# A change to a kernel

A Trainium2 kernel in raw Bass. Each change is traced through the code before it is run; then its result is given, and at the end why.

## The inputs

From the reference program:

~~~python
D_MODEL = 1024
BATCH = 1
SEQ = 256
DEPTH = 2
GRID_W = 64
CTX_LEN = 256
D_MIX = D_MODEL
CONF_W = D_MIX // 4
SCONV_W = D_MIX // 4
LRU_W = D_MIX // 2
MIX_HEAD_DIM = 64
MIX_HEADS = D_MIX // MIX_HEAD_DIM
CONF_K = 31
SCONV_K = 3
LRU_CONV_K = 4
CONF_PAD = ((CONF_K - 1) // 2, (CONF_K - 1) // 2)
SCONV_PAD = ((SCONV_K - 1) // 2, (SCONV_K - 1) // 2)
LRU_PAD = (LRU_CONV_K // 2, LRU_CONV_K - 1 - LRU_CONV_K // 2)
LRU_HEAD_DIM = 64
LRU_HEADS = LRU_W // LRU_HEAD_DIM
LRU_C = 8.0
D_FF = ((8 * D_MODEL // 3 + 127) // 128) * 128
N_EXPERTS = 8
TOP_K = 2
N_DENSE = (DEPTH + 1) // 2
N_MOE = DEPTH // 2
EPS = 1e-6
SPLITS = (CONF_W, 2 * CONF_W, 2 * CONF_W + SCONV_W, 2 * CONF_W + 2 * SCONV_W,
          2 * CONF_W + 3 * SCONV_W, 2 * CONF_W + 3 * SCONV_W + LRU_W)
W_IN_COLS = 2 * CONF_W + 3 * SCONV_W + 2 * LRU_W
C_X_START = SPLITS[4]
C_X_END = SPLITS[5]
kernel_name = 'hybrid_conformer_shortconv_rglru_moe_dit'
~~~

The reference program's inputs, by name, type and shape:

~~~text
x: float32 [1, 256, 1024]
c: float32 [1, 1024]
ctx: float32 [1, 256, 1024]
c_ctx: float32 [1024]
w_mod: float32 [2, 1024, 6144]
b_mod: float32 [2, 6144]
g_norm1: float32 [2, 1024]
g_norm2: float32 [2, 1024]
w_in: float32 [2, 1024, 2304]
conf_w: float32 [2, 31, 256]
conf_b: float32 [2, 256]
conf_ln_g: float32 [2, 256]
conf_ln_b: float32 [2, 256]
sconv_w: float32 [2, 3, 256]
lru_conv_w: float32 [2, 4, 512]
lru_conv_b: float32 [2, 512]
lru_wa: float32 [2, 2, 8, 64, 64]
lru_ba: float32 [2, 2, 512]
lru_wx: float32 [2, 2, 8, 64, 64]
lru_bx: float32 [2, 2, 512]
lru_lam: float32 [2, 2, 512]
g_mix: float32 [2, 1024]
w_out: float32 [2, 1024, 1024]
ffn_w1: float32 [1, 1024, 2816]
ffn_w3: float32 [1, 1024, 2816]
ffn_w2: float32 [1, 2816, 1024]
router_w: float32 [1, 1024, 8]
router_b: float32 [1, 8]
moe_w1: float32 [1, 8, 1024, 2816]
moe_w3: float32 [1, 8, 1024, 2816]
moe_w2: float32 [1, 8, 2816, 1024]
g_final: float32 [1024]
~~~

## The kernel

This version passes the check below. Parts that the changes do not touch are left out, as marked.

~~~python
import concourse.bass as bass
from concourse import mybir
from contextlib import ExitStack
F32 = mybir.dt.float32
F32R = mybir.dt.float32r
I32 = mybir.dt.int32
U32 = mybir.dt.uint32
ALU = mybir.AluOpType
ACT = mybir.ActivationFunctionType
AXX = mybir.AxisListType.X
P = 128
D = 1024
KD = D // P
NC = 256
NX = 256
T = NC + NX
GRID = 64
ROWS = NX // GRID
DFF = 2816
KF = DFF // P
KG = KF // 2
# ... lines 22 to 28 stand in the diff
CONF_PAD = CONF_K // 2
CW = 2048
RAW = 5
SPL = 3
WIN_ORDER = [0, 1, 4, 3, 2, 5, 6, 7, 8]
NWIN, NWOUT = 9, 4
UP, DOWN = 2 * KF // 2, KF // 2
PER_EXPERT = UP + DOWN
# ... lines 37 to 39 left out
E_SLOT = [s for n in (5, 5, 4, 5, 5, 4, 5) for s in range(n)]
assert len(E_SLOT) == PER_EXPERT and max(E_SLOT) < RAW
GATHER = UP + 4
UPC = [(m, 2 * q, 2, 1024 * g, 1024) for g in range(2) for m in range(2) for q in range(4)]
# ... lines 44 to 46 left out
W1_FIRST, W3_FIRST = (0, 8, 16), (4, 12, 19)
# ... lines 48 to 50 left out
SEL_AT, PICK_AT = 5, UP
# ... lines 52 to 59 left out
def parts_at(where, j):
    return [p for p in where if where[p] == j]
# ... lines 62 to 81 left out
]):
    _t, _rows = table(_parts)
    for _name, _row, _k in _t:
# ... lines 85 to 90 stand in the diff
    def __call__(self, *name):
        self.n += 1
        if name and not self.again:
            assert name not in self.marks
            self.marks[name] = self.n
        return 1
SPLIT = [("w_in", 0, c) for c in WIN_ORDER] + [("w_out", 0, c) for c in range(NWOUT)]
# ... lines 98 to 109 left out
def schedule():
    chunks = [("x", 0), ("x", 1)] + [("mod", 0, j) for j in range(NORM1)] + SPLIT[:SPL]
# ... lines 112 to 116 left out
POS = {c: n for n, c in enumerate(CHUNKS)}
def width(c):
    return KG * P if c[0] == "down" else CW
def program(nc, a, out, known, marks):
    def at(*name):
        return known[name] if known else 1
    ctx = ExitStack()
    with ctx:
        def sem(name):
            return ctx.enter_context(nc.semaphore(name))
        cursor = [-(-nc.sbuf_base // 64) * 64]
        def sb(name, shape, dt=F32):
            size = 4
            for s in shape[1:]:
                size *= s
            t = nc.alloc_sbuf_tensor_at(name, shape, dt, offset=cursor[0])
            cursor[0] += -(-size // 32) * 32
            return t
        ident = sb("ident", [P, P])
        ones_d = sb("ones_d", [P, P])
        ones_h = sb("ones_h", [P, KD, HEADS])
        eps = sb("eps", [P, 1])
# ... lines 139 to 148 left out
        raw = sb("raw", [P, RAW, CW])
# ... lines 150 to 155 left out
        rs = sb("rs", [P, T])
# ... lines 157 to 165 left out
        sp_ = sb("sp_", [P, 2, NC + 2 + NX + 2 * GRID])
        y = sb("y", [P, KD, T])
        assert cursor[0] <= nc.sbuf_usable_end, cursor[0]
        cursor[0] = area
# ... lines 170 to 173 left out
        cursor[0] = rest
        rows_sb = sb("rows_sb", [P, 4, P])
        cursor[0] = rest
        f_hi = sb("f_hi", [P, KG, T], F32R)
        f_lo = sb("f_lo", [P, KG, T], F32R)
        cursor[0] = area
        hT = sb("hT", [P, KD, NX])
        ht_hi = sb("ht_hi", [P, 2, D], F32R)
        ht_lo = sb("ht_lo", [P, 2, D], F32R)
        sel = sb("sel", [P, 2, CAP], F32R)
        selT = sb("selT", [P, NX], F32R)
        hc_hi = sb("hc_hi", [P, KD, CAP], F32R)
# ... lines 186 to 191 stand in the diff
        y_lo = sb("y_lo", [P, D], F32R)
        rw = sb("rw", [P, KD, NE])
        rb = sb("rb", [1, NE])
# ... lines 195 to 202 left out
        comb = sb("comb", [P, 2, TURNS])
        pos = sb("pos", [P, 2, TURNS])
        pos1 = sb("pos1", [P, 2, 1])
        cw1 = sb("cw1", [P, 2, 1])
        warm = sb("warm", [P, 1])
        slot_w = sb("slot_w", [P, 1])
        full = sb("full", [P, NE])
        rev = sb("rev", [P, NE])
        again = sb("again", [P, 2, 8])
        again_i = sb("again_i", [P, 2, 8], I32)
        key = sb("key", [P, NE])
        skey = sb("skey", [P, NE])
        thr = sb("thr", [P, NE])
# ... lines 216 to 223 stand in the diff
        assert cursor[0] <= nc.sbuf_usable_end, cursor[0]
        cursor[0] = gates_at
        one = sb("one", [1, P])
        before = sb("before", [P, P])
        all1 = sb("all1", [P, P])
        iota_s = sb("iota_s", [P, CAP])
# ... lines 230 to 232 left out
        hidx = sb("hidx", [P, 256])
        gsx = sb("gsx", [P, 256])
        y_x = sb("y_x", [P, 256])
# ... lines 236 to 241 stand in the diff
        fo = sb("fo", [P, 2, D])
        bank = [ctx.enter_context(nc.psum_tensor(f"bank{i}", [P, 512], F32)) for i in range(8)]
        MOD, STAT = bank[6], bank[7]
        pe_done, act_done, dve_done, pool_done = sem("pe_done"), sem("act_done"), sem("dve_done"), sem("pool_done")
        table_in, gate_in, rout_in, stored = sem("table_in"), sem("gate_in"), sem("rout_in"), sem("stored")
        raw_in = [sem(f"raw_in{s}") for s in range(RAW)]
# ... lines 248 to 253 stand in the diff
            arrived[c] = level[n % RAW]
        e_arrived, e_level = [], [0] * RAW
        for j in range(PER_EXPERT):
            e_level[E_SLOT[j]] += 16
            e_arrived.append(e_level[E_SLOT[j]])
# ... lines 259 to 289 left out
                w = a["ffn_w2"][0].rearrange("(k p) c -> p k c", p=P)
                return w[:, KG * l:KG * l + KG, P * c[2]:P * c[2] + P]
            return (a["ctx"] if l == 0 else a["x"])[0].rearrange("(t p) c -> p t c", p=P)
# ... lines 293 to 300 stand in the diff
            return STAT[:, 0:256] if j % 2 else MOD[:, 256:512]
        def evacuated(c):
# ... lines 303 to 318 left out
        def _(sp):
            def load(c):
                n = POS[c]
                slot = raw[:, n % RAW, :]
                if n >= RAW:
                    sp.wait_ge(free_sem(CHUNKS[n - RAW]), at(*free_name(CHUNKS[n - RAW])))
                if c[0] == "up":
                    dst = slot.rearrange("p (k w c) -> p k w c", k=KD, w=2)
                    f = P * (KG * c[1] + c[2])
                    for w, name in enumerate(("ffn_w1", "ffn_w3")):
                        src = a[name][0].rearrange("(k p) c -> p k c", p=P)[:, :, f:f + P]
# ... lines 330 to 334 left out
            def gate_weights(l):
                for w, name in enumerate(("lru_wa", "lru_wx")):
                    for d in range(2):
                        src = a[name][l, d].rearrange("(t u) i j -> u i t j", u=2)
                        for u in range(2):
                            half = slice(64 * u, 64 * u + 64)
                            sp.dma_start(G[half, 8 * d + 4 * w:8 * d + 4 * w + 4, half], src[u])\
                              .then_inc(gate_in, 16)
            for n, (parts, _, _) in enumerate(TABLES):
                for name, row, rows in parts:
                    src = a[name]
# ... lines 346 to 351 left out
            sp.wait_ge(pool_done, at("G_zero"))
            gate_weights(0)
            for c in CHUNKS[2 + NORM1:]:
                if c == ("up", 0, 5):
# ... lines 356 to 374 stand in the diff
                before = max([i for i in range(j) if E_SLOT[i] == E_SLOT[j]], default=None)
                if before is None:
                    sp.wait_ge(dve_done, at("e_lo", last[E_SLOT[j]]) - K + shift)
                elif before < SPL:
                    sp.wait_ge(dve_done, at("next_lo", before) - K + shift)
                else:
                    sp.wait_ge(dve_done, at("e_lo", before) + shift)
                if top:
                    sp.wait_ge(x_pe, at("x_mm", last[E_SLOT[j]] if before is None else before))
# ... lines 384 to 390 stand in the diff
                sp.wait_ge(free_sem(c), at(*free_name(c)))
            sp.wait_ge(pe_done, at("mm", ORD[("w_out", 1, NWOUT - 1)]))
            sp.dma_start(rw[:, :, :], a["router_w"][0].rearrange("(k p) e -> p k e", p=P)).then_inc(rout_in, 16)
            sp.dma_start(rb[:, :], a["router_b"]).then_inc(rout_in, 16)
# ... lines 395 to 423 stand in the diff
        @block.gpsimd
        def _(pool):
            def own():
                if pool_n.n:
                    pool.wait_ge(pool_done, pool_n.n)
            for m, v in ((ident, 0.0), (ones_d, 1.0 / D), (eps, EPS)):
                own()
                nc.gpsimd.memset(m[:, :], v).then_inc(pool_done, pool_n())
            own()
            nc.gpsimd.affine_select(out=ident[:, :], in_=ident[:, :], compare_op=ALU.not_equal, fill=1.0, base=0,
                                    pattern=[[-1, P]], channel_multiplier=1).then_inc(pool_done, pool_n("ident"))
# ... lines 435 to 478 left out
            nc.gpsimd.iota(iota_e[:, :], pattern=[[1, NE]], base=0, channel_multiplier=0,
                           allow_small_or_imprecise_dtypes=True).then_inc(pool_done, pool_n())
            own()
            nc.gpsimd.affine_select(out=before[:, :], in_=before[:, :], compare_op=ALU.is_gt, fill=0.0, base=0,
                                    pattern=[[1, P]], channel_multiplier=-1).then_inc(pool_done, pool_n("routing"))
            own()
            nc.gpsimd.memset(thr[:, :], 8.0 * (CAP + 1) - 0.5).then_inc(pool_done, pool_n())
            own()
            nc.gpsimd.memset(cap[:, :], float(CAP)).then_inc(pool_done, pool_n())
            own()
# ... lines 489 to 494 stand in the diff
                own()
                nc.gpsimd.memset(gm[XCAP * g:XCAP * g + XCAP, g:g + 1], 1.0).then_inc(pool_done, pool_n())
                own()
                nc.gpsimd.iota(iota_x[:, XCAP * g:XCAP * g + XCAP], pattern=[[1, XCAP]], base=CAP, channel_multiplier=0,
                               allow_small_or_imprecise_dtypes=True)\
                    .then_inc(pool_done, pool_n(*(("caps",) if g == XGROUP - 1 else ())))
            for nothing in (y_hi, y_lo, selT):
                own()
                nc.gpsimd.memset(nothing[:, :].bitcast(F32), 0.0).then_inc(pool_done, pool_n(*(("no_y",) if nothing is selT else ())))
        @block.tensor
        def _(pe):
            def mm(dst, lhsT, rhs, first, last):
                return nc.tensor.matmul(dst, lhsT, rhs, start=first, stop=last)
# ... lines 508 to 537 left out
            def modulation(l, j):
                c = ("mod", l, j)
                slot = POS[c] % RAW
# ... lines 541 to 688 left out
            def back(d0, done, count, name, top=False):
                for d in range(d0, d0 + 4):
                    dst = bank[BACK[d // 2]][:, 256 * (d % 2):256 * (d % 2) + 256]
                    mm(dst, y_hi[:, P * d:P * d + P], selT[:, :], True, False)
                    i = mm(dst, y_lo[:, P * d:P * d + P], selT[:, :], False, not top)
                    if top:
                        i = mm(dst, y_x[:, P * (d % 2):P * (d % 2) + P], selTx[:, d // 2, :], False, True)
                i.then_inc(done, count(name, d0 // 4))
            def x_mm(j):
                slot = raw[:, E_SLOT[j], :]
                pe.wait_ge(exp_in[E_SLOT[j]], e_arrived[j])
                if j < UP:
                    m, k0, nk, c0, nc_ = UPC[j]
                    bw = 256 if nc_ == 1024 else P
                    col = P if nc_ == 256 else 0
# ... lines 704 to 712 left out
                else:
                    for kk in range(2):
                        k = 2 * (j - UP) + kk
                        u, place = x_place(k)
# ... lines 717 to 722 left out
            def x_turn(n, b):
# ... lines 724 to 726 left out
                for t in range(2):
                    i = nc.tensor.transpose(bank[b][:, P * t:P * t + P], hidx[:, P * t:P * t + P], ident[:, :])
                i.then_inc(x_pe, xpe_n("x_turn", n))
            def x_sel():
                for t in range(2):
                    mm(bank[7][:, 256:257], sel_x[:, t, :].bitcast(F32), cw1[:, t, :], t == 0, t == 1)
# ... lines 733 to 738 stand in the diff
                    for n, (src, t) in enumerate([(ht_hi, 0), (ht_hi, 1), (ht_lo, 0), (ht_lo, 1)]):
                        i = mm(bank[Y_X][:, XCAP * k:XCAP * k + XCAP], src[:, t, P * k:P * k + P],
                               sel_x[:, t, 0:XCAP], n == 0, n == 3)
                i.then_inc(x_pe, xpe_n("x_gather"))
            def expert(turn_no, top=False, top_back=False):
                de, ae = turn_no * Kd, turn_no * Ka
                def turn(p):
# ... lines 746 to 759 left out
                def up(j):
                    m, k0, nk, c0, nc_ = UPC[j]
# ... lines 762 to 805 left out
                for j in range(UP, PER_EXPERT):
# ... lines 807 to 830 left out
                    if j == GATHER + 1:
                        gather("next_gather", 1)
            pe.wait_ge(dve_done, at("first_sel"))
# ... lines 834 to 841 stand in the diff
            expert(0, top=True)
            marks[("per_expert", "pe")] = pe_n.n - n0
# ... lines 844 to 864 stand in the diff
                    pe.wait_ge(fin_dve, at("fin_y", d))
                    i = nc.tensor.transpose(bank[2 * t + d // 4][:, P * (d % 4):P * (d % 4) + P],
                                            fy[:, d, P * t:P * t + P], ident[:, :])
                i.then_inc(fin_pe, fpe_n("fin_turn", t))
        @block.scalar
        def _(act):
# ... lines 871 to 890 left out
            def h_high(l, w, which, dst, name):
                for d in range(KD):
                    act.wait_ge(dve_done, at("t", l, w, d))
                    for s in which:
                        shift = modT[:, l, 8 * (0 if w == 1 else 3) + d, s:s + 1]
# ... lines 896 to 1061 left out
            def expert(turn_no, top=False):
                pp, de = turn_no * Kp, turn_no * Kd
                act.wait_ge(act_done, at("table") - Ka + turn_no * Ka)
                nc.scalar.activation(warm[:, :], eps[:, :], ACT.Silu).then_inc(act_done, act_n("table"))
                def hd_high(p):
                    n = part_cols(p) // P
                    act.wait_ge(pe_done, at("e_turn", p) + pp)
                    nc.scalar.activation(hd_hi[:, 4 * p:4 * p + n, :],
                                         bank[6 + p % 2][:, 0:n * P].rearrange("p (k c) -> p k c", c=CAP), ACT.Copy)\
                        .then_inc(act_done, act_n("e_hd_hi", p))
                for j in range(PER_EXPERT):
                    n = j + SPL
                    act.wait_ge(pe_done, at("e_mm", j) + pp)
                    if j == PER_EXPERT - 1:
                        act.wait_ge(dve_done, at("e_slot_w") + de)
                        for half in range(2):
                            nc.scalar.activation(y_hi[:, 512 * half:512 * half + 512], bank[4 + half][:, :], ACT.Copy,
                                                 scale=slot_w[:, :]).then_inc(act_done, act_n("e_y_hi", half))
                    if n < PER_EXPERT:
                        e_hi(n, pp, turn_no * e_level[E_SLOT[n]], "e_hi")
                    else:
                        n -= PER_EXPERT
                        e_hi(n, pp, (turn_no + 1) * e_level[E_SLOT[n]], "next_hi")
                    if j == SEL_AT:
                        act.wait_ge(pe_done, at("e_turned") + pp)
                        nc.scalar.activation(selT[:, :], bank[6][:, 0:NX], ACT.Copy)\
                            .then_inc(act_done, act_n("e_selT"))
                    for p in parts_at(TURN_AT, j - 1):
                        hd_high(p)
                    for p in parts_at(SILU_AT, j):
                        if p >= 2:
                            act.wait_ge(dve_done, at("e_hid", p - 2) + de)
                        nc.scalar.activation(gs[:, p % 2, 0:part_cols(p)], bank[p % 2][:, 0:part_cols(p)], ACT.Silu)\
                            .then_inc(act_done, act_n("e_silu", p))
                    if top:
                        x_step(j)
                    if j in (GATHER + 1, GATHER + 2):
                        gathered(pp, "next_gather", j - GATHER - 1, "next_hc")
            for j in range(SPL):
                e_hi(j, 0, 0, "first_hi")
            for part in range(2):
                gathered(0, "first_gather", part, "first_hc")
            n0 = act_n.n
# ... lines 1105 to 1121 stand in the diff
                nc.scalar.activation(fo[:, t, 0:512], bank[2 * t][:, :], ACT.Copy)\
                    .then_inc(fin_act, fact_n("fin_o", t))
        @block.vector
        def _(dve):
            V = nc.vector
            def own(back=0):
                dve.wait_ge(dve_done, dve_n.n - back)
# ... lines 1129 to 1139 left out
            def normed(l, w, which, low_part):
# ... lines 1141 to 1149 left out
                def lo_of(d):
                    dve.wait_ge(act_done, at("h_hi", l, w, d))
                    for s in which:
                        shift = modT[:, l, 8 * (0 if w == 1 else 3) + d, s:s + 1]
# ... lines 1154 to 1449 left out
            V.tensor_scalar(pos[:, :, 0:NE], pos[:, :, 0:NE], -1.0, None, ALU.add).then_inc(dve_done, dve_n())
            V.tensor_scalar(rev[:, :], iota_e[:, :], -1.0, float(NE), ALU.mult, ALU.add).then_inc(dve_done, dve_n())
            own()
            V.scalar_tensor_tensor(key[:, :], MOD[:, RANK + 2 * NE:RANK + 3 * NE], float(NE), rev[:, :],
                                   ALU.mult, ALU.add).then_inc(dve_done, dve_n())
            own()
            V.max(skey[:, :], key[:, :]).then_inc(dve_done, dve_n())
            own()
            V.max_index(order_u[:, :], skey[:, :], key[:, :]).then_inc(dve_done, dve_n())
# ... lines 1459 to 1466 stand in the diff
                    dve.wait_ge(act_done, at("ht_hi", t, half))
                    V.tensor_tensor(ht_lo[:, t, cols], bank[2 * t + half][:, :], ht_hi[:, t, cols].bitcast(F32),
                                    ALU.subtract).then_inc(dve_done, dve_n())
            Kp, Ka, Kd = (at("per_expert", x) for x in ("pe", "act", "dve"))
            def pick(turn, name, shift):
                dve.wait_ge(dve_done, dve_n.n + shift)
                c = dve.value_load(col_i[0:1, bass.ds(turn, 1)], min_val=0, max_val=TURNS - 1)
                column = bass.ds(c, 1)
                V.tensor_copy(pos1[:, :, :], pos[:, :, column]).then_inc(dve_done, dve_n())
                V.tensor_copy(cw1[:, :, :], comb[:, :, column]).then_inc(dve_done, dve_n())
                dve.wait_ge(dve_done, dve_n.n + shift)
                for t in range(2):
                    V.tensor_scalar(sel[:, t, :], iota_s[:, :], pos1[:, t, :], None, ALU.is_equal)\
                        .then_inc(dve_done, dve_n(*((name,) if t else ())))
            def e_low(j, shift, high, name):
# ... lines 1482 to 1491 stand in the diff
                if j == SEL_AT + 1:
                    dve.wait_ge(x_pe, at("x_turned"))
                    V.tensor_copy(slot_wx[:, :], bank[7][:, 256:257]).then_inc(x_dve, xdve_n("x_slot_w"))
                    for g in range(XGROUP):
                        V.tensor_scalar(selTx[:, g, :], bank[7][:, 0:NX], gm[:, g:g + 1], None, ALU.mult)\
                            .then_inc(x_dve, xdve_n(*(("x_selT",) if g == XGROUP - 1 else ())))
                for n in parts_at(X_HID_AT, j):
# ... lines 1499 to 1504 left out
            def expert(turn_no, top=False):
# ... lines 1506 to 1513 left out
                for j in range(PER_EXPERT):
# ... lines 1515 to 1540 left out
                    for p in parts_at(TURN_AT, j - 2):
                        hd_low(p)
                    if n < PER_EXPERT:
                        e_low(n, ae, "e_hi", "e_lo")
                    else:
                        e_low(n - PER_EXPERT, ae, "next_hi", "next_lo")
                    if j == PICK_AT:
# ... lines 1548 to 1611 stand in the diff
            dve.wait_ge(fin_act, at("fin_sd"))
            V.reciprocal(rs[:, 0:NX], rs[:, 0:NX]).then_inc(fin_dve, fdve_n())
            dve.wait_ge(fin_dve, fdve_n.n)
            for d in range(KD):
                V.scalar_tensor_tensor(fy[:, d, :], xT[:, d, NC:T], colv("g_final", d), rs[:, 0:NX],
                                       ALU.mult, ALU.mult).then_inc(fin_dve, fdve_n("fin_y", d))
            for t in range(2):
                dve.wait_ge(fin_act, at("fin_o", t))
                V.tensor_copy(fo[:, t, 512:D], bank[2 * t + 1][:, :])\
                    .then_inc(fin_dve, fdve_n(*(("fin_out",) if t else ())))
# ... lines 1622 to 1625 left out
def build(nc, shapes, known):
    aps = {n: nc.dram_tensor(f"in_{n}", shape, F32, kind="ExternalInput").ap() for n, shape in shapes.items()}
    out = nc.dram_tensor("out_0", (1, NX, D), F32, kind="ExternalOutput").ap()
    marks = {}
    program(nc, aps, out, known, marks)
    return marks
def kernel(**inputs):
# ... lines 1633 to 1637 left out
    marks = build(bacc.Bacc("TRN2", target_bir_lowering=False, num_devices=1), shapes, None)
# ... lines 1639 to 1642 left out
~~~

## The check

Each version is built for the chip and then run in the instruction-level simulator with its race detector on. The run must end, and the outputs must be finite and agree with the reference within bounds. A version can fail by a data race, a semaphore race, a deadlock, NaN or inf, wrong values, a read of memory that it has not written, or a refusal by the build. The simulator fills memory that was never written with NaN and refuses most reads of bytes that still belong to an earlier tile.

## Change 1, to the kernel above

~~~diff
--- before.py
+++ after.py
@@ -22,7 +22,13 @@
 NE = 8
 CAP = 128
 MORE = 3
+NT = 4
+NS = NE - NT
 TURNS = NE + MORE + 1
+SCAP = 64
+S_SILU_AT = {0: 3, 1: 11, 2: 18}
+S_HID_AT = {0: 7, 1: 15, 2: 21}
+S_TURN_AT = {0: 8, 1: 16, 2: 22}
 HEADS = D // 64
 EPS = 1e-6
 CONF_K, SCONV_K, LRU_K = 31, 3, 4
@@ -85,6 +91,10 @@
         COL[_name] = COLS + _row
     TABLES.append((_t, _rows, COLS))
     COLS += _rows
+def s_place(kt):
+    if kt < 16:
+        return 4 * (kt // 8) + kt % 4, kt % 8 // 4
+    return (8 + kt % 2, (kt - 16) // 2) if kt < 20 else (10, kt - 20)
 class Count:
     def __init__(self, marks):
         self.n, self.marks, self.again = 0, marks, False
@@ -186,6 +196,7 @@
         hc_lo = sb("hc_lo", [P, KD, CAP], F32R)
         gs = sb("gs", [P, 2, 512])
         hid = sb("hid", [P, 2, 512])
+        hds = nc.alloc_sbuf_tensor_at("hds", [P, KF // 2, P], F32, offset=cursor[0])
         hd_hi = sb("hd_hi", [P, KF, CAP], F32R)
         hd_lo = sb("hd_lo", [P, KF, CAP], F32R)
         y_hi = sb("y_hi", [P, D], F32R)
@@ -216,8 +227,15 @@
         cap = sb("cap", [P, NE])
         order_u = sb("order_u", [P, NE], U32)
         order_f = sb("order_f", [P, TURNS])
-        order_i = sb("order_i", [P, TURNS], I32)
-        col_i = sb("col_i", [P, TURNS], I32)
+        order_t = sb("order_t", [P, TURNS])
+        order_i = sb("order_i", [P, TURNS + 1], I32)
+        col_i = sb("col_i", [P, TURNS + 1], I32)
+        extra = sb("extra", [P, 8])
+        extra_i = sb("extra_i", [P, 1], I32)
+        pos1_s = sb("pos1_s", [P, 2, 1])
+        cw1_s = sb("cw1_s", [P, 2, 1])
+        slot_ws = sb("slot_ws", [P, 1])
+        gm_s = sb("gm_s", [P, 2])
         slot_wx = sb("slot_wx", [P, 1])
         gm = sb("gm", [P, XGROUP])
         selTx = sb("selTx", [P, XGROUP, NX])
@@ -236,6 +254,9 @@
         assert cursor[0] <= gates_at + 16 * P * 4, cursor[0]
         cursor[0] = area
         hdx = sb("hdx", [P, 6, P])
+        hcs = sb("hcs", [P, KD, SCAP])
+        y_s = sb("y_s", [P, 512])
+        sel_s = sb("sel_s", [P, 2, P], F32R)
         cursor[0] = area
         fq = sb("fq", [P, KD, NX])
         fy = sb("fy", [P, KD, NX])
@@ -248,6 +269,8 @@
         exp_in = [sem(f"exp_in{s}") for s in range(RAW)]
         fin_dve, fin_act, fin_pe = sem("fin_dve"), sem("fin_act"), sem("fin_pe")
         x_dve, x_act, x_pe = sem("x_dve"), sem("x_act"), sem("x_pe")
+        s_dve, s_act, s_pe = sem("s_dve"), sem("s_act"), sem("s_pe")
+        s_in = [sem(f"s_in{s}") for s in range(RAW)]
         arrived, level = {}, [0] * RAW
         for n, c in enumerate(CHUNKS):
             level[n % RAW] += 32 if c[0] == "up" else 16
@@ -293,8 +316,9 @@
         pe_n, act_n, dve_n, pool_n = (Count(marks) for _ in range(4))
         fpe_n, fact_n, fdve_n = (Count(marks) for _ in range(3))
         xpe_n, xact_n, xdve_n = (Count(marks) for _ in range(3))
+        spe_n, sact_n, sdve_n = (Count(marks) for _ in range(3))
         LOGIT, RANK = 256, 288
-        BACK = (2, 3, 6, 7)
+        BACK, BACK_S = (2, 3, 6, 7), (1, 3, 5, 7)
         def mod_rows(l, j):
             if l == 0 and j < NORM1:
                 return bank[j % 6][:, 0:256]
@@ -356,19 +380,19 @@
                     sp.wait_ge(pe_done, at("gate", 0, 7))
                     gate_weights(1)
                 load(c)
-            def expert_chunk(e, j):
+            def expert_chunk(e, j, landed):
                 slot = raw[:, E_SLOT[j], :]
                 if j < UP:
                     m, k0, nk, c0, nc_ = UPC[j]
                     src = a[("moe_w1", "moe_w3")[m]][0].rearrange("e (k p) c -> (e k) p c", p=P)
                     src = src[bass.ds(e * KD + k0, nk), :, c0:c0 + nc_]
                     sp.dma_start(slot.rearrange("p (k c) -> p k c", k=nk), src.rearrange("k p c -> p k c"))\
-                      .then_inc(exp_in[E_SLOT[j]], 16)
+                      .then_inc(landed[E_SLOT[j]], 16)
                 else:
                     src = a["moe_w2"][0].rearrange("e (k p) c -> (e k) p c", p=P)
                     src = src[bass.ds(e * KF + 2 * (j - UP), 2), :, :]
                     sp.dma_start(slot.rearrange("p (k c) -> p k c", k=2), src.rearrange("k p c -> p k c"))\
-                      .then_inc(exp_in[E_SLOT[j]], 16)
+                      .then_inc(landed[E_SLOT[j]], 16)
             K = at("per_expert", "dve")
             last = {E_SLOT[j]: j for j in range(PER_EXPERT)}
             def slot_free(j, shift, top):
@@ -384,7 +408,7 @@
             def chunks(e, j0, j1, shift, top=False):
                 for j in range(j0, j1):
                     slot_free(j, shift, top)
-                    expert_chunk(e, j)
+                    expert_chunk(e, j, exp_in)
             def expert_of(turn):
                 return sp.value_load(order_i[0:1, bass.ds(turn, 1)], min_val=0, max_val=NE - 1)
             for c in CHUNKS[-RAW:]:
@@ -395,29 +419,50 @@
             sp.wait_ge(dve_done, at("order"))
             e = expert_of(0)
             for j in range(RAW):
-                expert_chunk(e, j)
+                expert_chunk(e, j, exp_in)
             sp.wait_ge(dve_done, at("first_lo", SPL - 1))
             chunks(e, RAW, PER_EXPERT, 0, True)
             e = expert_of(1)
             chunks(e, 0, RAW, K, True)
-            with sp.Fori(1, NE - 1, 1) as turn:
+            with sp.Fori(1, NT - 1, 1) as turn:
                 e = expert_of(turn)
                 chunks(e, RAW, PER_EXPERT, turn * K)
                 e = expert_of(turn + 1)
                 chunks(e, 0, RAW, (turn + 1) * K)
-            e = expert_of(NE - 1)
-            chunks(e, RAW, PER_EXPERT, (NE - 1) * K)
+            e = expert_of(NT - 1)
+            chunks(e, RAW, PER_EXPERT, (NT - 1) * K)
             sp.wait_ge(dve_done, at("again"))
-            e = expert_of(NE)
-            chunks(e, 0, SPL, NE * K)
+            e = expert_of(NT)
+            chunks(e, 0, SPL, NT * K)
             with sp.Fori(0, MORE, 1) as r:
-                e = expert_of(NE + r)
-                after = expert_of(NE + 1 + r)
+                e = expert_of(NT + r)
+                after = expert_of(NT + 1 + r)
                 left = sp.value_load(again_i[0:1, 0, bass.ds(r, 1)], min_val=0, max_val=NE)
                 with sp.If(left > 0):
-                    chunks(e, SPL, PER_EXPERT, (NE + r) * K)
-                    chunks(after, 0, SPL, (NE + 1 + r) * K)
+                    chunks(e, SPL, PER_EXPERT, (NT + r) * K)
+                    chunks(after, 0, SPL, (NT + 1 + r) * K)
                 sp.nop()
+            done = (NT - 1 + sp.value_load(extra_i[0:1, 0:1], min_val=0, max_val=MORE)) * K
+            Ks = at("per_s", "pe")
+            def s_chunks(e, j0, j1, shift, first=False):
+                for j in range(j0, j1):
+                    before = max([i for i in range(j) if E_SLOT[i] == E_SLOT[j]], default=None)
+                    if before is not None:
+                        sp.wait_ge(s_pe, at("s_mm", before) + shift)
+                    elif first:
+                        sp.wait_ge(dve_done, (at("next_lo", j) if j < SPL else at("e_lo", last[E_SLOT[j]])) + done)
+                    else:
+                        sp.wait_ge(s_pe, at("s_mm", last[E_SLOT[j]]) - Ks + shift)
+                    expert_chunk(e, j, s_in)
+            e = expert_of(NE)
+            s_chunks(e, 0, RAW, 0, True)
+            with sp.Fori(0, NS - 1, 1) as turn:
+                e = expert_of(turn + NE)
+                s_chunks(e, RAW, PER_EXPERT, turn * Ks)
+                e = expert_of(turn + NE + 1)
+                s_chunks(e, 0, RAW, (turn + 1) * Ks)
+            e = expert_of(TURNS - 1)
+            s_chunks(e, RAW, PER_EXPERT, (NS - 1) * Ks)
             sp.wait_ge(fin_dve, at("fin_out"))
             sp.dma_start(out[0].rearrange("(t p) c -> p t c", p=P), fo[:, :, :]).then_inc(stored, 16)
             sp.wait_ge(stored, 16)
@@ -489,6 +534,20 @@
             nc.gpsimd.memset(gm[:, :], 0.0).then_inc(pool_done, pool_n())
             own()
             nc.gpsimd.memset(thr[:, 0:1], 8.0 * (CAP + XCAP + 1) - 0.5).then_inc(pool_done, pool_n())
+            own()
+            nc.gpsimd.memset(thr[:, NT:NE], 8.0 * (SCAP + 1) - 0.5).then_inc(pool_done, pool_n())
+            own()
+            nc.gpsimd.memset(cap[:, NT:NE], float(SCAP)).then_inc(pool_done, pool_n())
+            own()
+            nc.gpsimd.memset(gm_s[:, :], 0.0).then_inc(pool_done, pool_n())
+            for g in range(2):
+                own()
+                nc.gpsimd.memset(gm_s[SCAP * g:SCAP * g + SCAP, g:g + 1], 1.0).then_inc(pool_done, pool_n())
+            own()
+            nc.gpsimd.memset(order_i[:, TURNS:TURNS + 1], 0).then_inc(pool_done, pool_n())
+            own()
+            nc.gpsimd.memset(col_i[:, TURNS:TURNS + 1], 0).then_inc(pool_done, pool_n())
+            own()
             own()
             nc.gpsimd.memset(cap[:, 0:1], float(CAP + XCAP)).then_inc(pool_done, pool_n())
             for g in range(XGROUP):
@@ -733,6 +792,79 @@
                 for t in range(2):
                     i = nc.tensor.transpose(bank[7][:, P * t:P * t + P], sel_x[:, t, :].bitcast(F32), ident[:, :])
                 i.then_inc(x_pe, xpe_n("x_turned"))
+            def s_gather(b, name):
+                for k in range(KD):
+                    for n, (src, t) in enumerate([(ht_hi, 0), (ht_hi, 1), (ht_lo, 0), (ht_lo, 1)]):
+                        i = mm(bank[b][:, SCAP * k:SCAP * k + SCAP], src[:, t, P * k:P * k + P],
+                               sel_s[:, t, 0:SCAP], n == 0, n == 3)
+                i.then_inc(s_pe, spe_n(name))
+            def s_back(d0, done, count, name):
+                for d in range(d0, d0 + 4):
+                    i = mm(bank[BACK_S[d // 2]][:, 256 * (d % 2):256 * (d % 2) + 256],
+                           y_s[:, P * (d % 4):P * (d % 4) + P], selTx[:, d // 4, :], True, True)
+                i.then_inc(done, count(name, d0 // 4))
+            def s_expert(n, first=False):
+                Kd, Ka = at("per_s", "dve"), at("per_s", "act")
+                sd, sa = n * Kd, n * Ka
+                def turned(g):
+                    pe.wait_ge(s_dve, at("s_hid", g) + sd)
+                    if g:
+                        pe.wait_ge(s_act, at("s_hd", g - 1) + sa)
+                    for t in range(4 if g < 2 else 3):
+                        i = nc.tensor.transpose(bank[6][:, P * t:P * t + P], hid[:, 0, P * t:P * t + P], ident[:, :])
+                    i.then_inc(s_pe, spe_n("s_turn", g))
+                if first:
+                    pe.wait_ge(act_done, at("next_hc") + more_a)
+                else:
+                    pe.wait_ge(s_dve, at("s_hc") - Kd + sd)
+                for j in range(PER_EXPERT):
+                    slot = raw[:, E_SLOT[j], :]
+                    if j in W1_FIRST[1:]:
+                        pe.wait_ge(s_act, at("s_silu", W1_FIRST.index(j) - 1) + sa)
+                    if j in W3_FIRST[1:]:
+                        pe.wait_ge(s_dve, at("s_hid", W3_FIRST.index(j) - 1) + sd)
+                    if j == W3_FIRST[0] and first:
+                        pe.wait_ge(s_dve, at("s_add", 3))
+                    pe.wait_ge(s_in[E_SLOT[j]], e_arrived[j] + n * e_level[E_SLOT[j]])
+                    if j < UP:
+                        m, k0, nk, c0, nc_ = UPC[j]
+                        bw, col = nc_ // 2, 256 if nc_ == 256 else 0
+                        for kk in range(nk):
+                            for g in range(2):
+                                o = nc_ * kk + bw * g
+                                i = mm(bank[2 * m][SCAP * g:SCAP * g + SCAP, col:col + bw], hcs[:, k0 + kk, :],
+                                       slot[:, o:o + bw], k0 + kk == 0, k0 + kk == KD - 1)
+                    else:
+                        for kk in range(2):
+                            k = 2 * (j - UP) + kk
+                            u, place = s_place(k)
+                            pe.wait_ge(s_act, at("s_hd", k // 8) + sa)
+                            for g in range(2):
+                                o = D * kk + 512 * g
+                                i = mm(bank[4][SCAP * g:SCAP * g + SCAP, :], hds[:, u, SCAP * place:SCAP * place + SCAP],
+                                       slot[:, o:o + 512], k == 0, k == KF - 1)
+                    i.then_inc(s_pe, spe_n("s_mm", j))
+                    if j == 0 and first:
+                        for half in range(2):
+                            pe.wait_ge(dve_done, at("e_y", half) + more_d)
+                            back(4 * half, s_pe, spe_n, "s_back")
+                    elif j == 0:
+                        pe.wait_ge(s_act, at("s_y") - Ka + sa)
+                        pe.wait_ge(s_dve, at("s_selT") - Kd + sd)
+                        for half in range(2):
+                            s_back(4 * half, s_pe, spe_n, "s_back")
+                    if j == SEL_AT:
+                        pe.wait_ge(s_dve, at("s_add", KD - 1) + sd)
+                        for t in range(2):
+                            mm(bank[5][:, 256:257], sel_s[:, t, :].bitcast(F32), cw1_s[:, t, :], t == 0, t == 1)
+                        for t in range(2):
+                            i = nc.tensor.transpose(bank[5][:, P * t:P * t + P], sel_s[:, t, :].bitcast(F32), ident[:, :])
+                        i.then_inc(s_pe, spe_n("s_turned"))
+                    for g in parts_at(S_TURN_AT, j):
+                        turned(g)
+                    if j == GATHER:
+                        pe.wait_ge(s_dve, at("s_sel") + sd)
+                        s_gather(7, "s_gather")
             def x_gather():
                 pe.wait_ge(x_dve, at("x_sel"))
                 for k in range(KD):
@@ -834,8 +966,11 @@
             for part in range(2):
                 gather("first_gather", part)
             x_gather()
+            pe.wait_ge(s_dve, at("s_first_sel"))
+            s_gather(3, "s_first_gather")
             pe.wait_ge(act_done, at("first_hc"))
             pe.wait_ge(x_dve, at("x_hc"))
+            pe.wait_ge(s_dve, at("s_first_hc"))
             pe.wait_ge(dve_done, at("first_lo", SPL - 1))
             pe.wait_ge(pool_done, at("no_y"))
             n0 = pe_n.n
@@ -844,21 +979,30 @@
             pe_n.n, pe_n.again = n0, True
             expert(1, top_back=True)
             pe_n.n = n0
-            with pe.Fori(2, NE, 1) as e:
+            with pe.Fori(2, NT, 1) as e:
                 expert(e)
             pe_n.n = n0
             pe.wait_ge(dve_done, at("again"))
             with pe.Fori(0, MORE, 1) as r:
                 left = pe.value_load(again_i[0:1, 0, bass.ds(r, 1)], min_val=0, max_val=NE)
                 with pe.If(left > 0):
-                    expert(r + NE)
+                    expert(r + NT)
                 pe.nop()
-            pe.wait_ge(fin_dve, at("last_y"))
+            done = NT - 1 + pe.value_load(extra_i[0:1, 0:1], min_val=0, max_val=MORE)
+            more_d, more_a = done * Kd, done * Ka
+            n0 = spe_n.n
+            s_expert(0, first=True)
+            marks[("per_s", "pe")] = spe_n.n - n0
+            spe_n.n, spe_n.again = n0, True
+            with pe.Fori(1, NS, 1) as n:
+                s_expert(n)
+            pe.wait_ge(s_act, at("s_y") + (NS - 1) * at("per_s", "act"))
+            pe.wait_ge(s_dve, at("s_hc") + (NS - 1) * at("per_s", "dve"))
             for half in range(2):
-                back(4 * half, fin_pe, fpe_n, "last_back")
+                s_back(4 * half, fin_pe, fpe_n, "last_back")
             for d in range(KD):
                 pe.wait_ge(fin_dve, at("fin_sq", d))
-                i = mm(bank[5][:, 0:NX], ones_d[:, :], fq[:, d, :], d == 0, d == KD - 1)
+                i = mm(bank[6][:, 0:NX], ones_d[:, :], fq[:, d, :], d == 0, d == KD - 1)
             i.then_inc(fin_pe, fpe_n("fin_ms"))
             for t in range(2):
                 for d in range(KD):
@@ -1105,17 +1249,41 @@
             expert(0, top=True)
             marks[("per_expert", "act")] = act_n.n - n0
             act_n.n, act_n.again = n0, True
-            with act.Fori(1, NE, 1) as e:
+            with act.Fori(1, NT, 1) as e:
                 expert(e)
             act_n.n = n0
             act.wait_ge(dve_done, at("again"))
             with act.Fori(0, MORE, 1) as r:
                 left = act.value_load(again_i[0:1, 0, bass.ds(r, 1)], min_val=0, max_val=NE)
                 with act.If(left > 0):
-                    expert(r + NE)
+                    expert(r + NT)
                 act.nop()
+            def s_expert(n):
+                sp_, sd = n * at("per_s", "pe"), n * at("per_s", "dve")
+                for j in range(PER_EXPERT):
+                    for g in parts_at(S_SILU_AT, j):
+                        w = 512 if g < 2 else 384
+                        act.wait_ge(s_pe, at("s_mm", j) + sp_)
+                        if g:
+                            act.wait_ge(s_dve, at("s_hid", g - 1) + sd)
+                        nc.scalar.activation(gs[:, 0, 0:w], bank[0][:, 0:w], ACT.Silu).then_inc(s_act, sact_n("s_silu", g))
+                    for g in parts_at(S_TURN_AT, j):
+                        u = 4 if g < 2 else 3
+                        act.wait_ge(s_pe, at("s_turn", g) + sp_)
+                        nc.scalar.activation(hds[:, 4 * g:4 * g + u, :],
+                                             bank[6][:, 0:u * P].rearrange("p (u c) -> p u c", c=P), ACT.Copy)\
+                            .then_inc(s_act, sact_n("s_hd", g))
+                act.wait_ge(s_pe, at("s_mm", PER_EXPERT - 1) + sp_)
+                act.wait_ge(s_dve, at("s_slot_w") + sd)
+                nc.scalar.activation(y_s[:, :], bank[4][:, :], ACT.Copy, scale=slot_ws[:, :]).then_inc(s_act, sact_n("s_y"))
+            n0 = sact_n.n
+            s_expert(0)
+            marks[("per_s", "act")] = sact_n.n - n0
+            sact_n.n, sact_n.again = n0, True
+            with act.Fori(1, NS, 1) as n:
+                s_expert(n)
             act.wait_ge(fin_pe, at("fin_ms"))
-            nc.scalar.activation(rs[:, 0:NX], bank[5][:, 0:NX], ACT.Sqrt, bias=eps[:, :])\
+            nc.scalar.activation(rs[:, 0:NX], bank[6][:, 0:NX], ACT.Sqrt, bias=eps[:, :])\
                 .then_inc(fin_act, fact_n("fin_sd"))
             for t in range(2):
                 act.wait_ge(fin_pe, at("fin_turn", t))
@@ -1459,8 +1627,11 @@
             own()
             V.tensor_copy(order_f[:, 0:NE], order_u[:, :]).then_inc(dve_done, dve_n())
             own()
-            V.tensor_copy(order_i[:, 0:NE], order_f[:, 0:NE]).then_inc(dve_done, dve_n("order"))
-            V.tensor_copy(col_i[:, 0:NE], order_f[:, 0:NE]).then_inc(dve_done, dve_n())
+            dve.wait_ge(pool_done, at("caps"))
+            V.tensor_copy(order_i[:, 0:NT], order_f[:, 0:NT]).then_inc(dve_done, dve_n("order"))
+            V.tensor_copy(order_i[:, NE:TURNS], order_f[:, NT:NE]).then_inc(dve_done, dve_n())
+            V.tensor_copy(col_i[:, 0:NT], order_f[:, 0:NT]).then_inc(dve_done, dve_n())
+            V.tensor_copy(col_i[:, NE:TURNS], order_f[:, NT:NE]).then_inc(dve_done, dve_n())
             for t in range(2):
                 for half in range(2):
                     cols = slice(512 * half, 512 * half + 512)
@@ -1482,10 +1653,10 @@
                 dve.wait_ge(act_done, at(high, j) + shift)
                 V.tensor_tensor(w_lo[:, j % SPL, :], raw[:, E_SLOT[j], :], w_hi[:, j % SPL, :].bitcast(F32),
                                 ALU.subtract).then_inc(dve_done, dve_n(name, j))
-            def add_back(d, done, level, count, name):
+            def add_back(d, done, level, count, name, banks=BACK):
                 dve.wait_ge(done, level)
                 V.scalar_tensor_tensor(xT[:, d, NC:T],
-                                       bank[BACK[d // 2]][:, 256 * (d % 2):256 * (d % 2) + 256],
+                                       bank[banks[d // 2]][:, 256 * (d % 2):256 * (d % 2) + 256],
                                        modT[:, 1, 40 + d, 1:2], xT[:, d, NC:T], ALU.mult, ALU.add)\
                     .then_inc(*count(name, d))
             def x_step(j):
@@ -1548,64 +1719,111 @@
                         pick(turn_no + 1, "next_sel", de)
                 dve.wait_ge(dve_done, dve_n.n + de)
                 V.memset(slot_w[:, :], 0.0).then_inc(dve_done, dve_n("e_end"))
+            def s_pick(turn, shift, name):
+                c = dve.value_load(col_i[0:1, bass.ds(turn, 1)], min_val=0, max_val=TURNS - 1)
+                column = bass.ds(c, 1)
+                V.tensor_copy(pos1_s[:, :, :], pos[:, :, column]).then_inc(s_dve, sdve_n())
+                V.tensor_copy(cw1_s[:, :, :], comb[:, :, column]).then_inc(s_dve, sdve_n())
+                dve.wait_ge(s_dve, sdve_n.n + shift)
+                for t in range(2):
+                    for g in range(2):
+                        V.tensor_scalar(sel_s[:, t, SCAP * g:SCAP * g + SCAP], iota_s[:, 0:SCAP], pos1_s[:, t, :], None,
+                                        ALU.is_equal).then_inc(s_dve, sdve_n(*((name,) if t and g else ())))
             pick(0, "first_sel", 0)
-            dve.wait_ge(pool_done, at("caps"))
             for t in range(2):
                 V.tensor_scalar(sel_x[:, t, :], iota_x[:, :], pos1[:, t, :], None, ALU.is_equal)\
                     .then_inc(x_dve, xdve_n(*(("x_sel",) if t else ())))
-            V.tensor_tensor(key[:, :], skey[:, :], thr[:, :], ALU.subtract).then_inc(dve_done, dve_n())
-            own()
-            V.scalar_tensor_tensor(full[:, :], key[:, :], 0.0, rev[:, :], ALU.is_gt, ALU.mult)\
-                .then_inc(dve_done, dve_n())
-            own()
-            V.max(again[:, 0, :], full[:, :]).then_inc(dve_done, dve_n())
-            own()
-            V.tensor_scalar(again[:, 1, :], again[:, 0, :], -1.0, float(NE), ALU.mult, ALU.add)\
-                .then_inc(dve_done, dve_n())
-            own()
-            V.tensor_scalar(again[:, 1, :], again[:, 1, :], float(NE - 1), None, ALU.min).then_inc(dve_done, dve_n())
-            own()
-            V.tensor_copy(again_i[:, :, :], again[:, :, :]).then_inc(dve_done, dve_n())
-            own()
-            V.tensor_scalar(order_f[:, NE:TURNS], iota_s[:, NE:TURNS], 0.0, None, ALU.add).then_inc(dve_done, dve_n())
-            own()
-            V.tensor_copy(col_i[:, NE:TURNS], order_f[:, NE:TURNS]).then_inc(dve_done, dve_n())
-            own()
-            for r in range(MORE + 1):
-                at_r = dve.value_load(again_i[0:1, 1, r:r + 1], min_val=0, max_val=NE - 1)
-                V.tensor_copy(order_f[:, NE + r:NE + r + 1], order_f[:, bass.ds(at_r, 1)]).then_inc(dve_done, dve_n())
-                V.tensor_copy(full[:, r:r + 1], cap[:, bass.ds(at_r, 1)]).then_inc(dve_done, dve_n())
-            own()
-            V.tensor_copy(order_i[:, NE:TURNS], order_f[:, NE:TURNS]).then_inc(dve_done, dve_n("again"))
-            own()
-            for r in range(MORE + 1):
-                e = dve.value_load(order_i[0:1, NE + r:NE + r + 1], min_val=0, max_val=NE - 1)
-                for t in range(2):
-                    V.tensor_tensor(pos[:, t, NE + r:NE + r + 1], pos[:, t, bass.ds(e, 1)], full[:, r:r + 1],
-                                    ALU.subtract).then_inc(dve_done, dve_n())
-                V.tensor_copy(comb[:, :, NE + r:NE + r + 1], comb[:, :, bass.ds(e, 1)]).then_inc(dve_done, dve_n())
+            s_pick(NE, 0, "s_first_sel")
             for j in range(SPL):
                 e_low(j, 0, "first_hi", "first_lo")
             dve.wait_ge(x_pe, at("x_gather"))
             V.tensor_copy(hcx[:, :, :], bank[Y_X][:, 0:KD * XCAP].rearrange("p (k c) -> p k c", c=XCAP))\
                 .then_inc(x_dve, xdve_n("x_hc"))
+            dve.wait_ge(s_pe, at("s_first_gather"))
+            V.tensor_copy(hcs[:, :, :], bank[3][:, :].rearrange("p (k c) -> p k c", c=SCAP))\
+                .then_inc(s_dve, sdve_n("s_first_hc"))
+            V.tensor_tensor(key[:, :], skey[:, :], thr[:, :], ALU.subtract).then_inc(dve_done, dve_n())
+            own()
+            V.scalar_tensor_tensor(full[:, :], key[:, :], 0.0, rev[:, :], ALU.is_gt, ALU.mult)\
+                .then_inc(dve_done, dve_n())
+            own()
+            V.max(again[:, 0, :], full[:, :]).then_inc(dve_done, dve_n())
+            own()
+            V.tensor_scalar(again[:, 1, :], again[:, 0, :], -1.0, float(NE), ALU.mult, ALU.add)\
+                .then_inc(dve_done, dve_n())
+            own()
+            V.tensor_scalar(again[:, 1, :], again[:, 1, :], float(NE - 1), None, ALU.min).then_inc(dve_done, dve_n())
+            own()
+            V.tensor_copy(again_i[:, :, :], again[:, :, :]).then_inc(dve_done, dve_n())
+            own()
+            V.tensor_scalar(extra[:, :], again[:, 0, :], 1.0, None, ALU.min).then_inc(dve_done, dve_n())
+            own()
+            for r in range(1, MORE):
+                V.tensor_tensor(extra[:, 0:1], extra[:, 0:1], extra[:, r:r + 1], ALU.add).then_inc(dve_done, dve_n())
+                own()
+            V.tensor_copy(extra_i[:, :], extra[:, 0:1]).then_inc(dve_done, dve_n())
+            V.tensor_scalar(order_t[:, NE:TURNS], iota_s[:, NE:TURNS], 0.0, None, ALU.add).then_inc(dve_done, dve_n())
+            own()
+            V.tensor_copy(col_i[:, NT:NE], order_t[:, NE:TURNS]).then_inc(dve_done, dve_n())
+            for r in range(MORE + 1):
+                at_r = dve.value_load(again_i[0:1, 1, r:r + 1], min_val=0, max_val=NE - 1)
+                V.tensor_copy(order_t[:, r:r + 1], order_f[:, bass.ds(at_r, 1)]).then_inc(dve_done, dve_n())
+                V.tensor_copy(full[:, r:r + 1], cap[:, bass.ds(at_r, 1)]).then_inc(dve_done, dve_n())
+            own()
+            V.tensor_copy(order_i[:, NT:NE], order_t[:, 0:MORE + 1]).then_inc(dve_done, dve_n("again"))
+            own()
+            for r in range(MORE + 1):
+                e = dve.value_load(order_i[0:1, NT + r:NT + r + 1], min_val=0, max_val=NE - 1)
+                for t in range(2):
+                    V.tensor_tensor(pos[:, t, NE + r:NE + r + 1], pos[:, t, bass.ds(e, 1)], full[:, r:r + 1],
+                                    ALU.subtract).then_inc(dve_done, dve_n())
+                V.tensor_copy(comb[:, :, NE + r:NE + r + 1], comb[:, :, bass.ds(e, 1)]).then_inc(dve_done, dve_n())
             n0 = dve_n.n
             expert(0, top=True)
             K = dve_n.n - n0
             marks[("per_expert", "dve")] = K
             dve_n.n, dve_n.again = n0, True
-            with dve.Fori(1, NE, 1) as e:
+            with dve.Fori(1, NT, 1) as e:
                 expert(e)
-            dve.wait_ge(dve_done, n0 + NE * K)
+            dve.wait_ge(dve_done, n0 + NT * K)
             dve_n.n = n0
             with dve.Fori(0, MORE, 1) as r:
                 left = dve.value_load(again_i[0:1, 0, bass.ds(r, 1)], min_val=0, max_val=NE)
                 with dve.If(left > 0):
-                    expert(r + NE)
+                    expert(r + NT)
                 dve.nop()
-            V.memset(warm[:, :], 0.0).then_inc(fin_dve, fdve_n("last_y"))
+            def s_expert(n, first=False):
+                sp_, sa, sd = (n * at("per_s", x) for x in ("pe", "act", "dve"))
+                for d in range(KD):
+                    add_back(d, s_pe, at("s_back", d // 4) + sp_, lambda *name: (s_dve, sdve_n(*name)), "s_add",
+                             BACK if first else BACK_S)
+                dve.wait_ge(s_pe, at("s_turned") + sp_)
+                V.tensor_copy(slot_ws[:, :], bank[5][:, 256:257]).then_inc(s_dve, sdve_n("s_slot_w"))
+                for g in range(2):
+                    V.tensor_scalar(selTx[:, g, :], bank[5][:, 0:NX], gm_s[:, g:g + 1], None, ALU.mult)\
+                        .then_inc(s_dve, sdve_n(*(("s_selT",) if g else ())))
+                for g, j in S_HID_AT.items():
+                    w = 512 if g < 2 else 384
+                    dve.wait_ge(s_act, at("s_silu", g) + sa)
+                    dve.wait_ge(s_pe, at("s_mm", j) + sp_)
+                    if g:
+                        dve.wait_ge(s_pe, at("s_turn", g - 1) + sp_)
+                    V.tensor_tensor(hid[:, 0, 0:w], gs[:, 0, 0:w], bank[2][:, 0:w], ALU.mult)\
+                        .then_inc(s_dve, sdve_n("s_hid", g))
+                dve.wait_ge(s_dve, sdve_n.n + sd)
+                s_pick(n + NE + 1, sd, "s_sel")
+                dve.wait_ge(s_pe, at("s_gather") + sp_)
+                V.tensor_copy(hcs[:, :, :], bank[7][:, :].rearrange("p (k c) -> p k c", c=SCAP))\
+                    .then_inc(s_dve, sdve_n("s_hc"))
+                dve.wait_ge(s_dve, sdve_n.n + sd)
+            n0 = sdve_n.n
+            s_expert(0, first=True)
+            marks[("per_s", "dve")] = sdve_n.n - n0
+            sdve_n.n, sdve_n.again = n0, True
+            with dve.Fori(1, NS, 1) as n:
+                s_expert(n)
             for d in range(KD):
-                add_back(d, fin_pe, at("last_back", d // 4), lambda *name: (fin_dve, fdve_n(*name)), "last_add")
+                add_back(d, fin_pe, at("last_back", d // 4), lambda *name: (fin_dve, fdve_n(*name)), "last_add", BACK_S)
                 dve.wait_ge(fin_dve, fdve_n.n)
                 V.tensor_tensor(fq[:, d, :], xT[:, d, NC:T], xT[:, d, NC:T], ALU.mult)\
                     .then_inc(fin_dve, fdve_n("fin_sq", d))
~~~

### Trace

1. Hunks in order.
 - Constants: NT=4 large turns, NS=4 small turns, SCAP=64, and the S_*_AT tables.
 - `s_place` maps a hidden tile to a unit and half.
 - `hds` is placed at the offset of `hd_hi`.
 - New small tensors: `order_t`, `extra`, `extra_i`, `pos1_s`, `cw1_s`, `slot_ws`, `gm_s`. `order_i` and `col_i` go to 13 columns.
 - `hcs`, `y_s`, `sel_s` follow `hdx` at `area`.
 - Semaphores s_dve, s_act, s_pe and s_in[5], with three counters and BACK_S=(1,3,5,7).
 - SP: `landed` argument, loops cut to NT, then `s_chunks`.
 - Pool: thresholds, caps and `gm_s`.
 - PE: `s_gather`, `s_back`, `s_expert`, and final banks 5→6.
 - ACT: `s_expert`.
 - DVE: reordered tables, `s_pick`, the later "again" computation and `s_expert`.

2. Spaces. `hds` takes 11·128·4 = 5632 bytes and `hd_hi` 11264, so it stays inside. At `area`: `hdx` 0–3071, `hcs` 3072–5119, `y_s` 5120–7167, `sel_s` 7168–8191, exactly the size of `hT`. `ht_hi` begins at 8192 and is not touched. The other tensors add about 256 bytes; the total cannot be formed from the printed lines.

3. Does the first `sel_s` write hit a live `hT`? `s_pick(NE, ...)` follows the `ht_lo` subtractions, which waited on "ht_hi" and so on the transposes of `hT`. The router product is earlier still. No conflict appears.

4. Routing tables. `order_i[0:4]` and `col_i[0:4]` hold the four fullest experts. Columns 8..11 of both hold `order_f[4:8]`. Columns 4..7 hold the repeat turns: `order_i[4:8]=order_t[0:4]` and `col_i[4:8]`=8..11, the shifted `pos` columns. Turn 3 picks `col_i[4]`=8; repeat turn r=2 picks `col_i[7]`=11. Small turn n picks n+9, and n=3 reads `col_i[12]`, which Pool set to 0 before "caps"; DVE now waits for "caps" before these copies. All columns have a writer.

5. Are three repeat turns enough? Assignments total 512 (256 tokens, two each). All of positions 4..7 above 64 needs 8·65=520, which is too many; positions 4,5,6 give three. Position 0 above CAP+XCAP together with 4,5,6 needs 161+6·65=551 if XCAP is 32. Positions 0,1,4 give three. A small expert holds at most 512/5=102, below 64+128. The capacities suffice.

6. `extra`: min(again,1) summed over r=0..2 by two adds, each followed by `own()`, then copied to `extra_i` before "again". SP and PE wait "again" first. With extra=1, `done` in SP is 4K, so at("next_lo", j)+4K is the fifth and last large turn. Slots 0..2 wait next_lo and slots 3,4 wait the last e_lo, so no raw slot is overwritten early. ACT's high part is read before each DVE low part.

7. Slot traffic. `e_arrived[j] + n*e_level[slot]` gives slot 0: 16..112 in turn 0, 128.. in turn 1, and up to 448 in turn 3. A reload waits `s_mm` of the previous occupant. j=0 of turn 1 waits at("s_mm",28)-Ks+Ks. Two loads are never in flight on one slot's semaphore.

8. Products. For nc_=1024 the two 512-column halves go to `bank[2*m]` partitions 0–63 and 64–127. The Trainium skill's PSUM page says zero regions are per bank and quadrant, so interleaved starts of g=0 and g=1 do not clear each other. The last part should be 512 then 256 columns (UPC tail is left out); columns 0–255 and 256–383 belong to groups that finish one after another, giving width 384. `s_place(18)`=(8,1) and `s_place(21)`=(10,1) agree with three transposed units. Both operands are F32.

9. Return path. `sel_s` holds the 64 slots twice, `gm_s` masks each half, and `s_back` for d=5 uses y columns 128–255 with `selTx[:,1,:]`, that is D columns 640–767. This is right.

10. PE/ACT/DVE cycle, turn 0:
 - j=0 waits next_hc, then e_y, and writes back into banks 2,3,6,7. j=4 waits s_add 3 before bank 2.
 - j=5 waits s_add 7 before bank 5.
 - j=8 waits s_silu 0 (needs s_mm 3). turned(0) waits s_hid 0, which needs s_mm 7 and s_turned.
 - j=12 waits s_hid 0; j=16 waits s_silu 1; turned(1) waits s_hid 1 and s_hd 0.
 - turned(2) follows j=22, while k=16 is first read at j=30.
 - j=26 waits s_sel, issued after s_hid 2. No wait looks forward on its own queue.

11. Middle turn 1. `s_back` waits s_y and s_selT of turn 0 and s_hc. Banks 1,3 were drained by s_add, 5 by s_selT, 7 by s_hc. Bank 4 is written again at j=22, after s_y. Bank 0's last reader, silu 2, precedes s_hid 2, on which turned(2) waited. `hds` is rewritten only after s_turn 0, behind the previous down products. The counts match between first and later turns: DVE 8+3+3+6+1=21, ACT 7.

12. Does `hid` or `gs` conflict at the boundary? DVE's s_hid 0 follows s_back, behind all large-turn transposes. ACT's silu 0 follows s_mm 3, behind PE's wait on e_y. Both are ordered.

13. Tail. `last_back` uses 1,3,5,7 after s_y and s_hc. The mean goes to bank 6, whose last reader s_hd 2 was awaited in the down products. `fq[:,5]` and `fq[:,6]` cover `y_s`; they follow last_back 1. `fq[:,3]` and `fq[:,4]` cover `hcs`, which nothing reads any more. Transposes to banks 1 and 3 follow fin_y.

14. Start. `s_gather(3, ...)` is issued without waiting first_hc or x_hc. Its safety needs that `gather` and `Y_X` use other banks; those lines are left out. Old readers of bank 3, ht_hi and ht_lo, are closed by s_first_sel. The result is copied into `hcs`, and PE waits "s_first_hc" before the experts.

15. Weighing. No fault follows from the printed lines. The riskiest access is `hcs` and `sel_s` living through all large turns over `area`, and the first bank-3 gather; `pe.wait_ge(s_dve, at("s_first_hc"))` and the layout after `hdx` close the printed part. The bank number of the unseen gather and the space total leave some risk. The forecast is a pass.

Verdict before the run: it passes the check (chance of passing: 77 in 100).

### Result

The version passed the check. It also gave the right result on a Trainium2 chip.

## Why change 1 passed

A near version failed with a data race:

~~~text
PsumBankConflict: PSUM bank conflict (core 0): PE WRITE(bank7) and the earlier DVE READ(bank7) both use PSUM bank 7, partitions 0-31, and nothing orders them: the earlier instruction is DVE instruction #1192 and engine PE is only synchronized with DVE instructions through #1191.
Prior Instruction I-14563 : DVE TensorCopy wait:S[s_pe]>=R[DVE_tmp_14560] out=[dt.float32@hcs_149_set:[[512, 128], [1, 512]]] in=[dt.float32@bank7_set:[[512, 128], [1, 512]]]  update:S[s_dve]++1
[cut]
~~~

From that version to this one:

~~~diff
--- before.py
+++ after.py
@@ -998,10 +998,10 @@
                 s_expert(n)
             pe.wait_ge(s_act, at("s_y") + (NS - 1) * at("per_s", "act"))
-            pe.wait_ge(s_dve, at("s_selT") + (NS - 1) * at("per_s", "dve"))
+            pe.wait_ge(s_dve, at("s_hc") + (NS - 1) * at("per_s", "dve"))
             for half in range(2):
                 s_back(4 * half, fin_pe, fpe_n, "last_back")
             for d in range(KD):
                 pe.wait_ge(fin_dve, at("fin_sq", d))
-                i = mm(bank[5][:, 0:NX], ones_d[:, :], fq[:, d, :], d == 0, d == KD - 1)
+                i = mm(bank[6][:, 0:NX], ones_d[:, :], fq[:, d, :], d == 0, d == KD - 1)
             i.then_inc(fin_pe, fpe_n("fin_ms"))
             for t in range(2):
@@ -1284,5 +1284,5 @@
                 s_expert(n)
             act.wait_ge(fin_pe, at("fin_ms"))
-            nc.scalar.activation(rs[:, 0:NX], bank[5][:, 0:NX], ACT.Sqrt, bias=eps[:, :])\
+            nc.scalar.activation(rs[:, 0:NX], bank[6][:, 0:NX], ACT.Sqrt, bias=eps[:, :])\
                 .then_inc(fin_act, fact_n("fin_sd"))
             for t in range(2):
~~~

The riskiest place is the hand-over after the last small turn. In each small turn `s_gather(7, "s_gather")` fills bank 7 and DVE copies it to `hcs`, including in the last turn, where nothing uses the result. `s_back` with `BACK_S` = (1,3,5,7) then writes bank 7 for d = 6 and 7. `pe.wait_ge(s_dve, at("s_hc") + (NS - 1) * at("per_s", "dve"))` orders that copy first.

The near version waited for `s_selT`, the 11th of the turn's 21 DVE increments, while `s_hc` is the 21st. The message fits: PE was synchronized through #1191, likely the last `s_pick` comparison, which PE awaited as `s_sel` at `GATHER`. The TensorCopy into `hcs`, #1192, was uncovered.

The mean also moved from bank 5 to bank 6. In bank 5, the product for d = 0 would wait only for `fin_sq` 0, while `last_add` 4 and 5 still had to read bank 5 (not run by itself).

The deciding rule is the message's: one bank, same partitions, nothing ordering the engines. The Trainium skill's PSUM page says such an overlap on the chip raises `PSUM_COLLISION` and gives wrong data; the near version on a chip is not run.

The trace in hindsight. The forecast was right. Step 13 decided it: "after s_y and s_hc" for `last_back`, and bank 6 for the mean, whose last reader `s_hd` 2 was awaited. Step 11's counts hold: 21 DVE and 7 ACT increments.

Step 11 is false in "Banks 1,3 were drained by s_add" for bank 1 in turn 1. Turn 0 returned through `BACK` = (2,3,6,7), so bank 1's last printed reader was the large turns' `e_silu` from `bank[p % 2]`. That lies behind PE's wait for `e_y`.

Step 15 put the most risk on `hcs` and `sel_s`, not on the closing wait. The result settles step 14's doubt about the left-out gather banks and step 2's space total. Step 5 rested on a guessed `XCAP` of 32, and step 3 on left-out router lines.

To carry over. When code after a pipelined loop reuses the loop's PSUM banks, take each bank's last reader in the final trip, including a prefetch copy whose result is unused, and check that the wait covers that increment. If a return path gets new banks, check that a reduction started while it drains does not share one.
